# A change to a kernel

A Trainium2 kernel in Tile. Each change is traced through the code before it is run; then its result is given, and at the end why.

## The inputs

From the reference program:

~~~python
D_MODEL = 1024
BATCH = 1
SEQ = 256
DEPTH = 2
N_MIXERS = 2
N_A = (DEPTH + 1) // N_MIXERS
N_B = DEPTH // N_MIXERS
S5_WIDTH = D_MODEL
S5_GROUP = 16
S5_GROUPS = S5_WIDTH // S5_GROUP
S5_STATE = 64
S5_CHUNK = 128
S5_DT_MIN = 1e-3
S5_DT_MAX = 1e-1
N_HEADS = 8
HEAD_DIM = D_MODEL // N_HEADS
ATTN_WIDTH = N_HEADS * HEAD_DIM
MOBA_BLOCK = 256
MOBA_TOPK = 3
Q_BLOCK = 128
ROPE_THETA = 500000.0
ROT_DIM = HEAD_DIM // 4
D_FF = 2816
MACARON_WEIGHT = 0.5
EPS = 1e-6
kernel_name = 'hybrid_s5_moba_macaron'
_drawn_inputs = setup_inputs
def setup_inputs(seed: int = 0) -> dict:
    key = jax.random.key(seed)
    ks = jax.random.split(key, 24)
    f32 = jnp.float32
    nrm = lambda k, shape, scale: jax.random.normal(k, shape, f32) * scale
    x = nrm(ks[0], (BATCH, SEQ, D_MODEL), 1.0)
    ffn_norm = 1.0 + nrm(ks[1], (DEPTH, 2, D_MODEL), 0.02)
    ffn_w_gate = nrm(ks[2], (DEPTH, 2, D_MODEL, D_FF), D_MODEL ** -0.5)
    ffn_w_up = nrm(ks[3], (DEPTH, 2, D_MODEL, D_FF), D_MODEL ** -0.5)
    ffn_w_down = nrm(ks[4], (DEPTH, 2, D_FF, D_MODEL), D_FF ** -0.5)
    mix_norm = 1.0 + nrm(ks[5], (DEPTH, D_MODEL), 0.02)
    s5_w_in = nrm(ks[6], (N_A, D_MODEL, S5_WIDTH), D_MODEL ** -0.5)
    s5_a_re = -0.5 + nrm(ks[7], (N_A, S5_GROUPS, S5_STATE), 0.01)
    s5_a_im = math.pi * jnp.arange(S5_STATE, dtype=f32)[None, None, :] + nrm(ks[8], (N_A, S5_GROUPS, S5_STATE), 0.01)
    s5_log_dt = jax.random.uniform(ks[9], (N_A, S5_GROUPS), f32, math.log(S5_DT_MIN), math.log(S5_DT_MAX))
    s5_b_re = nrm(ks[10], (N_A, S5_GROUPS, S5_STATE, S5_GROUP), (2 * S5_GROUP) ** -0.5)
    s5_b_im = nrm(ks[11], (N_A, S5_GROUPS, S5_STATE, S5_GROUP), (2 * S5_GROUP) ** -0.5)
    s5_c_re = nrm(ks[12], (N_A, S5_GROUPS, S5_GROUP, S5_STATE), S5_STATE ** -0.5)
    s5_c_im = nrm(ks[13], (N_A, S5_GROUPS, S5_GROUP, S5_STATE), S5_STATE ** -0.5)
    s5_d = nrm(ks[14], (N_A, S5_WIDTH), 1.0)
    s5_w_glu = nrm(ks[15], (N_A, S5_WIDTH, S5_WIDTH), S5_WIDTH ** -0.5)
    s5_w_out = nrm(ks[16], (N_A, S5_WIDTH, D_MODEL), S5_WIDTH ** -0.5)
    moba_w_qkv = nrm(ks[17], (N_B, D_MODEL, 3 * ATTN_WIDTH), D_MODEL ** -0.5)
    moba_q_norm = 1.0 + nrm(ks[18], (N_B, HEAD_DIM), 0.02)
    moba_k_norm = 1.0 + nrm(ks[19], (N_B, HEAD_DIM), 0.02)
    moba_w_out = nrm(ks[20], (N_B, ATTN_WIDTH, D_MODEL), ATTN_WIDTH ** -0.5)
    return {'x': x, 'ffn_norm': ffn_norm, 'ffn_w_gate': ffn_w_gate, 'ffn_w_up': ffn_w_up,
            'ffn_w_down': ffn_w_down, 'mix_norm': mix_norm, 's5_w_in': s5_w_in,
            's5_a_re': s5_a_re, 's5_a_im': s5_a_im, 's5_log_dt': s5_log_dt,
            's5_b_re': s5_b_re, 's5_b_im': s5_b_im, 's5_c_re': s5_c_re, 's5_c_im': s5_c_im,
            's5_d': s5_d, 's5_w_glu': s5_w_glu, 's5_w_out': s5_w_out,
            'moba_w_qkv': moba_w_qkv, 'moba_q_norm': moba_q_norm, 'moba_k_norm': moba_k_norm,
            'moba_w_out': moba_w_out}
def setup_inputs(seed=0):
    import zlib
    import numpy as np
    out = dict(_drawn_inputs(seed))
    spreads = {}
    factors = {'ffn_norm': 3.451,
     'mix_norm': 5.563,
     's5_a_re': 8.0,
     's5_b_re': 2.82,
     's5_b_im': 2.855,
     's5_c_re': 2.825,
     's5_c_im': 2.855,
     'moba_q_norm': 8.0,
     'moba_k_norm': 8.0}
    for name, (base, spread) in spreads.items():
        noise = np.random.default_rng([zlib.crc32(name.encode()), seed]).standard_normal(out[name].shape)
        drawn = base * np.exp(spread * noise) if base else spread * noise
        out[name] = __import__('jax').numpy.asarray(drawn.astype(out[name].dtype))
    for name, factor in factors.items():
        out[name] = (out[name] * factor).astype(out[name].dtype)
    return out
~~~

## The kernel

This version passes the check below. Parts that the changes do not touch are left out, as marked.

~~~python
import math
from contextlib import ExitStack
import numpy as np
import concourse.bass as bass
import concourse.tile as tile
from concourse import mybir
from concourse._compat import with_exitstack
F32 = mybir.dt.float32
F32R = mybir.dt.float32r
AF = mybir.ActivationFunctionType
OP = mybir.AluOpType
AX = mybir.AxisListType
# ... lines 13 to 27 left out
class Stream:
# ... lines 29 to 84 left out
    def pump(self, n=1):
        while n > 0 and self.can() and self.old(self.halves[self.ns][0]):
            self.split()
            n -= 1
    def get(self, u, i):
        s = self.first[u] + i
        while self.ns <= s:
            assert self.can(), (s, self.ns, self.nd)
            self.split()
        return self.hl[s][:2]
    def release(self, u, i):
        s = self.first[u] + i
        self.slots.append(self.hl.pop(s)[2])
@with_exitstack
def trunk_kernel(ctx: ExitStack, tc, x, ffn_norm, ffn_w_gate, ffn_w_up, ffn_w_down, mix_norm,
# ... lines 100 to 108 left out
    sp = ctx.enter_context(tc.tile_pool(name="small", bufs=2))
    fp = ctx.enter_context(tc.tile_pool(name="ffn", bufs=2))
    pp = ctx.enter_context(tc.tile_pool(name="ps", bufs=1, space=bass.MemoryType.PSUM))
    dp = ctx.enter_context(tc.tile_pool(name="scratch", bufs=1, space=bass.MemoryType.DRAM))
    def psM():
        return pp.tile([128, 512], F32, name="pM", tag="M", bufs=2)
    def psR():
        return pp.tile([128, 512], F32, name="pR", tag="R", bufs=2)
    def psA(i):
        return pp.tile([128, 512], F32, name=f"pA{i}", tag=f"A{i}", bufs=1)
    mm = nc.tensor.matmul
    NB = 8
# ... lines 121 to 125 left out
    where = {}
    GAIN = {"f00": None, "f01": 8, "f10": 16, "f11": 24, "s5": 32, "moba": 40}
    def add(key, load, gains=None):
        where[key] = len(units)
# ... lines 130 to 132 left out
        def f(t):
            v = t.rearrange("p (k c) -> p k c", c=512)
            cs = slice(j * 256, (j + 1) * 256)
            for k in range(0, 4, step):
                if ahead:
                    ahead.pop(0)()
                r = slice(a * 512 + k * 128, a * 512 + (k + step) * 128)
                for o, w in ((0, ffn_w_gate), (256, ffn_w_up)):
                    nc.sync.dma_start(v[:, k:k + step, o:o + 256],
                                      w[l, i, r, cs].rearrange("(k p) c -> p k c", p=128))
        return f
    def ld_rows(w, r0):
        def f(t):
            nc.sync.dma_start(t.rearrange("p (k c) -> p k c", c=1024),
                              w[r0:r0 + 256, :].rearrange("(k p) c -> p k c", p=128))
        return f
    def ld_cols(w, r0, c0):
        def f(t):
            nc.sync.dma_start(t.rearrange("p (k c) -> p k c", c=512),
                              w[r0:r0 + 512, c0:c0 + 512].rearrange("(k p) c -> p k c", p=128))
# ... lines 153 to 162 left out
        for nh in range(2):
# ... lines 164 to 190 left out
    ident = cst[:, 0:128]
# ... lines 192 to 224 left out
    st = Stream(nc, units, rp, hp)
    gT = cp.tile([128, 48], F32, name="gT")
    st.gT = gT
    def gains():
        ps = psR()
        nc.tensor.transpose(ps[:, 0:32], gn, ident[0:32, 0:32])
# ... lines 231 to 234 left out
    def more_gains():
        ps = psR()
        nc.tensor.transpose(ps[:, 0:16], gm2, ident[0:16, 0:16])
        nc.vector.tensor_copy(gT[:, 32:48], ps[:, 0:16])
    X = {}
    XP = [xp]
    Rr = {}
    def rsq(o, v, n):
# ... lines 243 to 246 left out
        nc.gpsimd.tensor_scalar(e, e, -0.5, 1.5, op0=OP.mult, op1=OP.add)
# ... lines 248 to 255 left out
    def prep(t, n, ph, sq=True):
        if (ph, "x") not in X:
            X.clear()
            X[ph, "x"] = True
            X["h"], X["l"] = home(XP[0], ph)
        hh = h[t][:, n * 512:(n + 1) * 512]
        ps = psR()
        pv = ps.rearrange("p (k c) -> p k c", c=128)
        for k in range(4):
            nc.tensor.transpose(pv[:, k, :], hh[:, k * 128:(k + 1) * 128], ident)
        xh, xl = (X[p][:, n * 4:n * 4 + 4, t * 128:t * 128 + 128] for p in "hl")
        nc.scalar.activation(xh, pv, AF.Copy)
        nc.vector.tensor_tensor(xl, pv, xh.bitcast(F32), op=OP.subtract)
        if sq:
            squares(t, n)
    def squares(t, n):
# ... lines 272 to 276 left out
        if n == 1:
            v = sp.tile([128, 1], F32, name="ms", tag="ms", bufs=4)
            nc.gpsimd.tensor_tensor(v, SS[t][:, 0:1], SS[t][:, 1:2], op=OP.add)
            nc.gpsimd.tensor_scalar(v, v, 1.0 / D, EPS, op0=OP.mult, op1=OP.add)
            r = sp.tile([128, 1], F32, name="rr", tag="rr", bufs=4)
            rsq(r, v, 1)
            Rr[t] = r
    RP = [None]
    def diag_of_r():
        for t in range(2):
            Rr["diag", t] = RP[0].tile([128, 128], F32, name="rdiag", tag="rdiag", bufs=2)
            nc.vector.tensor_scalar(Rr["diag", t], ident, Rr[t], None, op0=OP.mult)
    def rows_of_r():
        ps = psR()
        for t in range(2):
            mm(ps[:, t * 128:(t + 1) * 128], ones, Rr["diag", t], start=True, stop=True)
        Rr["row"] = RP[0].tile([128, 256], F32, name="rrow", tag="rrow", bufs=1)
        nc.vector.tensor_copy(Rr["row"], ps[:, 0:256])
    def finish(t, n, acc, scale):
        hh = h[t][:, n * 512:(n + 1) * 512]
        nc.vector.scalar_tensor_tensor(hh, acc, scale, hh, op0=OP.mult, op1=OP.add)
    def boundary(nxt, parts, acc, scale, mid=None, pumps=()):
        if nxt is not None and nxt[0] == "f":
            order = [(0, 0), (1, 0), (0, 1), (1, 1)]
        else:
            order = [(0, 0), (0, 1), (1, 0), (1, 1)]
        for i in range(2):
            for part in parts[:-1]:
                part(*order[i])
            if mid is not None and i == 0:
                mid()
        for i, (t, n) in enumerate(order):
            for part in parts[-1:] if i < 2 else parts:
                part(t, n)
            finish(t, n, acc[2 * t + n], scale)
            if nxt is None:
                store(t, n)
            elif i:
                prep(*order[i - 1], nxt)
            if i in pumps:
                st.pump()
    def entry_hooks(ph):
        return {2: [lambda: prep(1, 1, ph)]}
    def mm3(o, xh, xl, wh, wl, start, stop):
        mm(o, xh, wh, start=start, stop=False)
        mm(o, xh, wl, start=False, stop=False)
        mm(o, xl, wh, start=False, stop=stop)
    def product(o, t, uA, uB, hooks, pumps=(1, 5)):
        for k in range(8):
            for f in hooks.get(k, ()):
                f()
            u = (uA, uB)[k // 4]
            wh, wl = st.get(u, (k % 4) // 2)
            c = slice((k % 2) * 512, (k % 2) * 512 + 512)
            ts = slice(t * 128, t * 128 + 128)
            mm3(o, X["h"][:, k, ts], X["l"][:, k, ts], wh[:, c], wl[:, c], k == 0, k == 7)
            if k % 2:
                if k in pumps:
                    st.pump()
                if t == 1:
                    st.release(u, (k % 4) // 2)
    def bank_mm(acc, t, n, lh, ll, u, kks, first, last, tail=1):
        for kk in kks:
            wh, wl = st.get(u, kk)
            c = slice(n * 512, n * 512 + 512)
            xh, xl = (a[:, kk, t * 128:t * 128 + 128] for a in (lh, ll))
            o, stop = acc[2 * t + n], last and kk == kks[-1]
            mm(o, xh, wh[:, c], start=first and kk == kks[0], stop=False)
            mm(o, xh, wl[:, c], start=False, stop=False)
            w = 512 // tail
            for a in range(0, 512, w):
                mm(o[:, a:a + w], xl, wh[:, n * 512 + a:n * 512 + a + w], start=False, stop=stop)
# ... lines 349 to 354 left out
    def ffn(tag, nxt, hooks, fill, to_rows, to_columns):
        V = nc.vector
        acc = [None] * 4
        AT, AC = {}, {}
        def gu(j, t, hooks):
            us = [where[tag, "g", j, a] for a in range(2)]
            ps = psM()
            ts = slice(t * 128, t * 128 + 128)
            for k in range(8):
                for fn in hooks.get(k, ()):
                    fn()
                fill(0.7)
                wh, wl = st.get(us[k // 4], (k % 4) // 2)
                c = slice((k % 2) * 512, (k % 2) * 512 + 512)
                mm3(ps, X["h"][:, k, ts], X["l"][:, k, ts], wh[:, c], wl[:, c], k == 0, k == 7)
                if k % 2:
                    if k < 7 and (j, t, k) != (L, 1, 5):
                        st.pump()
                    if t == 1:
                        st.release(us[k // 4], (k % 4) // 2)
            gated(j, t, ps)
        def gu0():
            us = [where[tag, "g", 0, a] for a in range(2)]
            pt = [psA(2 * t) for t in range(2)]
            for q in range(4):
                u = us[q // 2]
                for t in range(2):
                    for f in hooks.get((q, t), ()):
                        f()
                    ts = slice(t * 128, t * 128 + 128)
                    fill(1.4)
                    wh, wl = st.get(u, q % 2)
                    for i, (part, w) in enumerate((("h", wh), ("l", wh), ("h", wl))):
                        for k in range(2):
                            mm(pt[t], X[part][:, 2 * q + k, ts], w[:, k * 512:k * 512 + 512],
                               start=q + i + k == 0, stop=q + i + k == 6)
                st.release(u, q % 2)
            return pt
        def gated(j, t, ps, pumps=1):
            sg = fp.tile([128, 512], F32, name="sg", tag="gr", bufs=2)[:, 0:256]
            nc.scalar.activation(sg, ps[:, 0:256], AF.Silu, scale=Rr[t])
            if (j, t) != (L, 1):
                st.pump(pumps)
            AC[t] = fp.tile([128, 256], F32, name="act", bufs=2)
            V.scalar_tensor_tensor(AC[t], ps[:, 256:512], Rr[t], sg, op0=OP.mult, op1=OP.mult)
        def tr(j, t):
            if t == 0:
                AT[j] = []
                for i, n in enumerate(("ah", "al")):
                    o = AO[2 * i + j % 2]
                    a2 = fp.tile([128, 640], F32R, name=n, bufs=2)
                    AT[j].append(a2[:, o:o + 512].rearrange("p (f c) -> p f c", c=256))
            ps = psR()
            pv = ps[:, 0:256].rearrange("p (f c) -> p f c", c=128)
            a = AC.pop(t)
            for f in range(2):
                nc.tensor.transpose(pv[:, f, :], a[:, f * 128:(f + 1) * 128], ident)
            ah, al = (x[:, :, t * 128:t * 128 + 128] for x in AT[j])
            nc.scalar.activation(ah, pv, AF.Copy)
            V.tensor_tensor(al, pv, ah.bitcast(F32), op=OP.subtract)
        def dn(j, f):
            u = where[tag, "d", j]
            for t in range(2):
                for n in range(2):
                    if j == 0 and f == 0:
                        acc[2 * t + n] = psA(2 * t + n)
                    bank_mm(acc, t, n, *AT[j], u, [f], j == 0 and f == 0, False)
                    fill(0.7)
                if t == 1:
                    st.release(u, f)
                st.pump()
# ... lines 426 to 437 left out
        def part(j, f):
            return lambda t, n: bank_mm(acc, t, n, *AT[j], where[tag, "d", j], [f], False, (j, f) == (L, 1))
        boundary(nxt, [part(L - 1, 1), part(L, 0), part(L, 1)], acc, 0.5, lambda: tr(L, 1))
        st.release(where[tag, "d", L - 1], 1)
        for i in range(2):
            st.release(where[tag, "d", L], i)
    def ffn_w(tag, nxt, entry):
        V = nc.vector
        acc = [None] * 4
        AT = {}
        def gu(j, f, hooks):
            us = [where[tag, "g", j, a] for a in range(2)]
            ps = psM()
            for k in range(8):
                for fn in hooks.get(k, ()):
                    fn()
                wh, wl = st.get(us[k // 4], (k % 4) // 2)
                xh, xl = X["h"][:, k, :], X["l"][:, k, :]
                for i in range(2):
                    c = (k % 2) * 512 + i * 256 + f * 128
                    o = ps[:, i * 256:(i + 1) * 256]
                    a, b = wh[:, c:c + 128], wl[:, c:c + 128]
                    mm(o, a, xh, start=k == 0 and i == 0, stop=False, skip_group_check=True)
                    mm(o, a, xl, start=False, stop=False, skip_group_check=True)
                    mm(o, b, xh, start=False, stop=k == 7, skip_group_check=True)
                if k % 2:
                    if k < 7 and (j, f, k) not in ((0, 0, 1), (L, 1, 5)):
                        st.pump()
                    if f == 1:
                        st.release(us[k // 4], (k % 4) // 2)
            return ps
        def act(j, f, ps):
            gr = fp.tile([128, 2, 256], F32, name="gr", bufs=2)
            V.tensor_tensor(gr, ps.rearrange("p (i c) -> p i c", i=2),
                            Rr["row"][:, None, :].to_broadcast([128, 2, 256]), op=OP.mult)
            sg = fp.tile([128, 256], F32, name="sg", bufs=1)
            nc.scalar.activation(sg, gr[:, 0, :], AF.Silu)
            if (j, f) != (L, 1):
                st.pump()
            a = fp.tile([128, 256], F32, name="act", bufs=2)
            V.tensor_tensor(a, gr[:, 1, :], sg, op=OP.mult)
            if f == 0:
                AT[j] = []
                for i, n in enumerate(("ah", "al")):
                    o = AO[2 * i + j % 2]
                    a2 = fp.tile([128, 640], F32R, name=n, bufs=2)
                    AT[j].append(a2[:, o:o + 512].rearrange("p (f c) -> p f c", c=256))
            ah, al = (x[:, f, :] for x in AT[j])
            nc.scalar.activation(ah, a, AF.Copy)
            V.tensor_tensor(al, a, ah.bitcast(F32), op=OP.subtract)
        def dn(j, f):
            u = where[tag, "d", j]
            for t in range(2):
                for n in range(2):
                    if j == 0 and f == 0:
                        acc[2 * t + n] = psA(2 * t + n)
                    bank_mm(acc, t, n, *AT[j], u, [f], j == 0 and f == 0, False, 2 if t + n == 2 else 1)
                if t == 1:
                    st.release(u, f)
                st.pump()
        L = NJ - 1
        for j in range(NJ):
            if j == 0:
                hooks = {}
                for k, fn in zip((0, 0, 2, 3, 4), (lambda: None, lambda: None, diag_of_r, lambda: warm(AF.Silu), rows_of_r)):
                    hooks.setdefault(k, []).append(fn)
                p0 = gu(0, 0, entry)
                hooks[4].append(lambda: act(0, 0, p0))
                p1 = gu(0, 1, hooks)
# ... lines 507 to 513 left out
        def part(j, f):
            return lambda t, n: bank_mm(acc, t, n, *AT[j], where[tag, "d", j], [f], False, (j, f) == (L, 1))
        boundary(nxt, [part(L - 1, 1), part(L, 0), part(L, 1)], acc, 0.5)
        st.release(where[tag, "d", L - 1], 1)
        for i in range(2):
            st.release(where[tag, "d", L], i)
    def tables(tp):
        V, P = nc.vector, nc.gpsimd
# ... lines 522 to 525 left out
        def ts(o, a, s1, s2, op0, op1, eng=V):
# ... lines 527 to 531 left out
        TT = T("tt", 2, 4, 4, 2, 16)
# ... lines 533 to 555 left out
        ps = psR()
        nc.tensor.transpose(ps[:, 0:32], scn[:, 0, :], ident[0:32, 0:32])
        nc.tensor.transpose(ps[:, 32:64], scn[:, 1, :], ident[0:32, 0:32])
        nc.tensor.transpose(ps[:, 64:96], dtb.rearrange("q g p -> q (g p)"), ident[0:32, 0:32])
# ... lines 560 to 562 left out
        i2 = ident[0:32, 0:32].rearrange("p (g n) -> p g n", g=2)
        V.reduce_sum(gm, i2, axis=AX.X)
        i16 = tp.tile([32, 16], F32, name="i16")
        P.tensor_tensor(i16, i2[:, 0], i2[:, 1], op=OP.add)
# ... lines 567 to 572 left out
        nc.scalar.activation(rho, are, AF.Exp, scale=4.0)
        yield
        ps = psR()
        nc.tensor.transpose(ps[0:32, 0:32], dnat, ident[0:32, 0:32])
# ... lines 577 to 586 left out
        def e_init(hf):
            qs = slice(16 * hf, 16 * hf + 16)
# ... lines 589 to 592 left out
        def e_step(m, q0=0, nq=16, part=None):
# ... lines 594 to 600 left out
            if part != 0:
                tt(o[:, 0], u[:, 0], v[:, 1], OP.subtract)
                tt(o[:, 1], u[:, 1], v[:, 0], OP.add)
# ... lines 604 to 610 left out
        pt(den, e0, e1, OP.add)
        pt(aim, ai, dt, OP.mult)
        pts(q, aim, 1.0 / TWO_PI, OP.mult, MAGIC, OP.add)
        pts(q, q, MAGIC, OP.subtract)
# ... lines 615 to 617 left out
        for k, c in enumerate((c1, c2, c3)):
            pts(e0, q, c, OP.mult)
            pt(y, y if k else aim, e0, OP.subtract)
        pts(y, y, 0.5, OP.mult)
        pt(y2, y, y, OP.mult)
        for k, n in enumerate(range(15, 1, -2)):
            if k:
                pt(sc, sc, cf7[:, k, :, None].to_broadcast([128, 2, 32]), OP.add)
# ... lines 626 to 628 left out
        pts(sc, sc, 1.0, OP.add)
        pt(sn, sn, y, OP.mult)
        rden = T("rden", 32)
        def dbl(s_o, c_o, s_i, c_i):
# ... lines 633 to 635 left out
            pts(c_o, e1, -2.0, OP.mult, 1.0, OP.add)
# ... lines 637 to 646 left out
        def cm(o, x, y):
            pt(u2, lt[:, :, :, x], lt[:, None, 0, :, y].to_broadcast([128, 2, 32]), OP.mult)
            pt(w2, lt[:, :, :, x], lt[:, None, 1, :, y].to_broadcast([128, 2, 32]), OP.mult)
            pt(lt[:, 0, :, o], u2[:, 0], w2[:, 1], OP.subtract)
            pt(lt[:, 1, :, o], u2[:, 1], w2[:, 0], OP.add)
# ... lines 652 to 655 left out
        pts(y, lr, -1.0, OP.add)
        pt(e0, y, ar, OP.mult)
        pt(e1, li, ai, OP.mult)
        pt(e0, e0, e1, OP.add)
# ... lines 660 to 662 left out
        pt(e0, e0, e1, OP.subtract)
# ... lines 664 to 683 left out
        def b_all(k):
# ... lines 685 to 688 left out
            else:
                u, v = (z.rearrange("p (i b x) -> p i b x", b=8, i=2) for z in (z0, z1))
                o = cb.rearrange("p b m i q n -> p b m i (q n)")[:, :, 1]
                tt(o[:, :, 0], u[:, 0], v[:, 1], OP.subtract)
                tt(o[:, :, 1], u[:, 1], v[:, 0], OP.subtract)
        def c_tr(i, a):
            ps = psR()
            for b in range(4):
                nc.tensor.transpose(ps[0:64, b * 128:(b + 1) * 128], cn[:, i, 4 * a + b, :], ident)
            pv = ps[0:64].rearrange("p (b q g n) -> p b q g n", b=4, g=2, n=16)
            for g in range(2):
                nc.scalar.activation(cb[g * 64:(g + 1) * 64, 4 * a:4 * a + 4, 0, i], pv[:, :, :, g, :], AF.Copy)
        HALF = [slice(0, 64), slice(64, 128)]
# ... lines 702 to 706 left out
        def sums(b, i):
# ... lines 708 to 713 left out
            tt(ZC[b][:, :, i, :, 16:80], x, y, (OP.subtract, OP.add)[i])
        def spread(b):
            d_diag(b)
            tv, mv = (o.rearrange("p i q s g n -> p (i q) s g n") for o in (TT, MPs[b % 2]))
            zv = ZC[b].rearrange("p m i q (s n) -> p m (i q) s n", n=16)
            for g, r in enumerate(HALF):
                nc.scalar.activation(tv[r, :, :, g, :], zv[r, 0, :, 1:5], AF.Copy)
                nc.scalar.activation(mv[r, :, :, g, :], zv[r, 1, :, 1:5], AF.Copy)
# ... lines 722 to 724 left out
        def t1_tab(b, i):
            t1 = tp.tile([128, 4, 128], F32, name="t1", tag="n0", bufs=2)
            ps = psR()
            for q4 in range(4):
                nc.tensor.transpose(ps[:, q4 * 128:(q4 + 1) * 128],
                                    MPs[b % 2][:, i, q4].rearrange("p s g n -> p (s g n)"), ident)
            nc.scalar.activation(t1.rearrange("p q c -> p (q c)"), ps, AF.Copy)
            nc.gpsimd.dma_start(dA[b][:, i * 512:(i + 1) * 512], t1.rearrange("p q c -> p (q c)"))
# ... lines 733 to 737 left out
        def t3_tab(b):
            t3 = t3s[b % 2]
            ps = psR()
            zc = ZC.pop(b)
            pk = ps[0:32, 0:256].rearrange("p (q t c) -> p q t c", q=4, c=16)
            for qq in range(4):
                for i in range(2):
                    mm(ps[0:32, qq * 64:(qq + 1) * 64], MPs[b % 2][:, i, qq, 3].rearrange("p g n -> p (g n)"),
                       zc[:, 0, i, qq, 0:64], start=qq == 0 and i == 0, stop=False, skip_group_check=True)
            mm(pk[:, :, 0, :], ident[0:32, 0:32], DG.pop(b), start=False, stop=True, skip_group_check=True)
            tv = t3.rearrange("p q t (g c) -> p q t g c", c=16)
            for s in range(4):
                for g in range(2):
                    nc.scalar.activation(tv[32 * s:32 * s + 32, :, s:4, g, :], pk[:, :, 0:4 - s, :], AF.Identity,
                                         scale=gm[:, g:g + 1])
            nc.gpsimd.dma_start(dB[b][:, 1024:1536], t3.rearrange("p q t c -> p (q t c)"))
        work = []
        def add_e(hf, b=None):
            at = E_AT
            for i, (c, f) in enumerate(((0.6, (e_init, hf)), (0.5, (e_step, 1)), (0.6, (e_step, 2)), (0.8, (e_step, 4)),
                         (1.4, (e_step, 8)), (1.3, (e_step, 16, 0, 16, 0)), (0.9, (e_step, 16, 0, 16, 1)),
                         (1.3, (e_step, 32, 0, 8, 0)), (0.9, (e_step, 32, 0, 8, 1)),
                         (1.3, (e_step, 32, 8, 8, 0)), (0.9, (e_step, 32, 8, 8, 1)), (0.0, (e_store, hf)))):
                if b is not None and i == 3:
                    add_spread(b)
                work.append((c, at, f, (), -4))
        def add_spread(b):
            work.append((0.0, B_AT, (spread, b), [(t3_tab, b), (t1_tab, b, 0), (t1_tab, b, 1)], 3 * (b - 1)))
        add_e(0)
        for k, w in enumerate((1.2, 1.2, 1.4)):
            work.append((w, B_AT, (b_all, k), (), -4))
        for b in range(NB):
            for w, f in ((1.2, (muls, b, 0)), (None, b - 1), (1.2, (muls, b, 1)), (0.7, (sums, b, 0)), (0.7, (sums, b, 1))):
                if w is not None:
                    work.append((w, B_AT, f, (), 0))
                elif b:
                    add_spread(b - 1)
        add_e(1, NB - 1)
        later = [(C_AT + 1.4 * k, c_tr) + divmod(k, 2) for k in range(4)]
        done = [-4]
        dma = list(zip(LOADS, loads))
        credit, then = 0.0, slot[0]
        while work or later or dma:
            now = slot[0]
            credit, then = min(credit + DENSE * (now - then), 1.5), now
            while dma and dma[0][0] <= now:
                dma.pop(0)[1]()
            if later and later[0][0] <= now:
                f = later.pop(0)
                f[1](*f[2:])
                done[0] += 1
            while work and work[0][1] <= now and credit >= work[0][0] and done[0] >= work[0][4]:
                w, _, f, pe, _ = work.pop(0)
                f[0](*f[1:])
                credit -= w
                t = max([now + LAG] + [a[0] + PACE for a in later])
                later += [(t + PACE * k,) + a for k, a in enumerate(pe)]
# ... lines 795 to 808 stand in the diff
        nc.sync.dma_start(TE[b], dE[b // 4].rearrange("p (i q c) -> p i q c", i=2, c=65)[:, :, (b % 4) * 4:(b % 4) * 4 + 4])
    def ld_b(b):
        TB[b] = LP[0].tile([128, 1536], F32, name="TB", bufs=3)
        nc.sync.dma_start(TB[b], dB[b])
    def s5(nxt, entry):
        V, P = nc.vector, nc.gpsimd
# ... lines 815 to 845 stand in the diff
            pv = [wp.tile([128, 2, 4, 64], F32, name=f"pv{i}", bufs=1) for i in range(2)]
            zi = wp.tile([128, 2, 4, 65], F32, name="zi", bufs=1)
            zo = wp.tile([128, 2, 4, 65], F32, name="zo", bufs=2)
            hr = wp.tile([128, 2, 4, 64], F32, name="hr", bufs=2)
            def bc(a, lo):
                return a[:, :, :, lo:lo + 64].to_broadcast([128, 2, 4, 64])
# ... lines 852 to 859 stand in the diff
                                     zi[:, i].rearrange("p q c -> p (q c)"), 0.0, op0=OP.mult, op1=OP.add)
            z = zo[:, :, :, 0:64]
            P.tensor_tensor(pv[0], z, bc(ec, 0), op=OP.mult)
            P.tensor_tensor(pv[1], z, bc(es, 0), op=OP.mult)
# ... lines 864 to 876 stand in the diff
                ld_e(b + 2)
        def y_out(b):
            tb = TB.pop(b)
            v2 = tb[:, 0:1024].rearrange("p (i q c) -> p i q c", i=2, c=128)
# ... lines 881 to 910 stand in the diff
                for i in range(4):
                    acc[i] = psA(i)
            gh, gl = GT["h"][:, b, :], GT["l"][:, b, :]
            wh, wl = st.get(u, b % 2)
            for o in os:
                d = acc[o // 2][:, (o % 2) * 256:(o % 2) * 256 + 256]
                c = slice(o * 128, o * 128 + 128)
                mm(d, wh[:, c], gh, start=b == 0 and o % 2 == 0, stop=False, skip_group_check=True)
                mm(d, wh[:, c], gl, start=False, stop=False, skip_group_check=True)
# ... lines 920 to 926 stand in the diff
            nc.scalar.activation(sg, acc[i].rearrange("p (a c) -> p a c", a=2), AF.Sigmoid)
            g = gf[i]
            V.tensor_tensor(g, g, sg, op=OP.mult)
            gh, gl = (GT[p][:, 2 * i:2 * i + 2, :] for p in "hl")
            V.tensor_copy(gh, g)
            V.tensor_tensor(gl, g, gh.bitcast(F32), op=OP.subtract)
        def so(b, t, n, last=False):
            u = where["so", b]
            if b == 0:
# ... lines 936 to 967 stand in the diff
            gate(i)
        for b in range(2):
            for t in range(2):
                for n in range(2):
                    so(b, t, n)
                if t == 1:
                    for i in range(2):
                        st.release(where["so", b], i)
                st.pump(2 - b * t)
        boundary(nxt, [lambda t, n: so(2, t, n), lambda t, n: so(3, t, n, True)], acc, 1.0, pumps=(1, 2))
        for b in (2, 3):
            for i in range(2):
                st.release(where["so", b], i)
        XP[0] = xp
    def moba(nxt):
        V, P = nc.vector, nc.gpsimd
        SCL = 128 ** -0.5
        with tc.tile_pool(name="moba", bufs=1) as wp:
            gq = wp.tile([128, 2, 128], F32, name="gq")
            for i, g in enumerate((moba_q_norm, moba_k_norm)):
                nc.sync.dma_start(gq[:, i, :], bass.AP(tensor=g.tensor, offset=g.offset,
                                                       ap=[[0, 128], [1, 128]]))
            vs = [wp.tile([128, D], F32, name=f"vs{t}") for t in range(2)]
            oa = wp.tile([128, 4224], F32R, name="oa")
            oh, ol = (oa[:, OO + 2048 * i:OO + 2048 * i + 2048].rearrange("p (k c) -> p k c", c=256)
                      for i in range(2))
            qkT, QS, QN, SC, PR, PT = {}, {}, {}, {}, {}, {}
            def chunk(kind, hh, t, hooks):
                uA, uB = where[kind, hh, 0], where[kind, hh, 1]
                ps = psM()
                product(ps, t, uA, uB, hooks)
                if kind == "v":
                    nc.scalar.activation(vs[t][:, hh * 512:(hh + 1) * 512], ps, AF.Identity, scale=Rr[t])
                    return
                qs = fp.tile([128, 512], F32, name="qs", tag="gr", bufs=2)
                nc.scalar.activation(qs, ps, AF.Identity, scale=Rr[t])
                ss = wp.tile([128, 4], F32, name="qss", bufs=2)
                sq = wp.tile([128, 128], F32, name="qsq", bufs=1)
                for i in range(4):
                    nc.scalar.activation(sq, qs[:, i * 128:(i + 1) * 128], AF.Square, accum_out=ss[:, i:i + 1])
                P.tensor_scalar(ss, ss, 1.0 / 128, EPS, op0=OP.mult, op1=OP.add)
                rs = wp.tile([128, 4], F32, name="qrs", bufs=2)
                rsq(rs, ss, 4)
                QS[kind, hh, t] = (qs, rs)
            def rope(kind, hh, t):
                qs, rs = QS.pop((kind, hh, t))
                qn = wp.tile([128, 4, 128], F32, name="qn", bufs=2)
# ... lines 1015 to 1021 left out
                m = [wp.tile([128, 4, 16], F32, name=f"rp{i}", bufs=1) for i in range(4)]
# ... lines 1023 to 1026 left out
                V.tensor_tensor(x1, m[0], m[1], op=OP.subtract)
                V.tensor_tensor(x2, m[2], m[3], op=OP.add)
                QN[kind, hh, t] = qn
            def qk_tr(kind, hh, t):
                if t == 0:
                    qkT[kind, hh] = wp.tile([128, 4, 256], F32, name=kind + "T", bufs=2)
                qn = QN.pop((kind, hh, t))
                ps = psR()
                pv = ps.rearrange("p (i c) -> p i c", c=128)
                for i in range(4):
                    nc.tensor.transpose(pv[:, i, :], qn[:, i, :], ident)
                nc.scalar.activation(qkT[kind, hh][:, :, t * 128:(t + 1) * 128], pv, AF.Copy)
            def scores(hd):
                hh, i = divmod(hd, 4)
                q, k = qkT["q", hh], qkT["k", hh]
                ps = psA(i)
                mm(ps[:, 0:128], q[:, i, 0:128], k[:, i, 0:128], start=True, stop=True)
                mm(ps[:, 128:384], q[:, i, 128:256], k[:, i, 0:256], start=True, stop=True)
                dv = ps.rearrange("p (a c) -> p a c", c=256)[:, :, 0:128]
                V.tensor_tensor(dv, dv, cmask[:, None, :].to_broadcast([128, 2, 128]), op=OP.add)
                mx = wp.tile([128, 2], F32, name="mx", bufs=3)
                V.reduce_max(mx[:, 0:1], ps[:, 0:128], axis=AX.X)
                V.reduce_max(mx[:, 1:2], ps[:, 128:384], axis=AX.X)
                V.tensor_scalar(mx, mx, -SCL, None, op0=OP.mult)
                SC[hd] = (ps, mx)
            def expo(hd):
                ps, mx = SC.pop(hd)
                pr = wp.tile([128, 384], F32, name="pr", bufs=4)
                sm = wp.tile([128, 2], F32, name="sm", bufs=4)
                nc.scalar.activation(pr[:, 0:128], ps[:, 0:128], AF.Exp, bias=mx[:, 0:1], scale=SCL,
                                     accum_out=sm[:, 0:1])
                nc.scalar.activation(pr[:, 128:384], ps[:, 128:384], AF.Exp, bias=mx[:, 1:2], scale=SCL,
# ... lines 1059 to 1065 left out
            def p_tr(hd):
                pr, _ = PR.pop(hd)
                ps = psR()
                for i in range(3):
                    nc.tensor.transpose(ps[:, i * 128:(i + 1) * 128], pr[:, i * 128:(i + 1) * 128], ident)
                PT[hd] = wp.tile([128, 384], F32, name="pT", bufs=7)
                nc.scalar.activation(PT[hd], ps[:, 0:384], AF.Copy)
            def p_v(hd):
                p = PT.pop(hd)
                ps = psR()
                c = slice(hd * 128, hd * 128 + 128)
                mm(ps[:, 0:256], vs[0][:, c], p[:, 0:256], start=True, stop=False)
                mm(ps[:, 128:256], vs[1][:, c], p[:, 256:384], start=False, stop=True)
                nc.scalar.activation(oh[:, hd, :], ps[:, 0:256], AF.Copy)
                V.tensor_tensor(ol[:, hd, :], ps[:, 0:256], oh[:, hd, :].bitcast(F32), op=OP.subtract)
            plan = {}
            def at(slot, fn, *a):
                plan.setdefault(divmod(slot, 4), []).append(lambda: fn(*a))
# ... lines 1084 to 1093 left out
            for i, (kind, hh, t) in enumerate(prods):
                hooks = {2 * s + 1: plan.get((i, s), []) for s in range(4)}
                if i == 0:
                    hooks.update(entry_hooks("moba"))
                chunk(kind, hh, t, hooks)
            acc = [None] * 4
            def mo(b, t, n, last=False):
                u = where["mo", b]
                if b == 0:
                    acc[2 * t + n] = psA(2 * t + n)
                bank_mm(acc, t, n, oh[:, 2 * b:2 * b + 2, :], ol[:, 2 * b:2 * b + 2, :], u, [0, 1], b == 0, last)
            for b in range(2):
                for t in range(2):
                    for n in range(2):
                        mo(b, t, n)
                    if t == 1:
                        for i in range(2):
                            st.release(where["mo", b], i)
                    for fn in plan.get((12, 2 * b + t), []):
# ... lines 1113 to 1115 left out
                    st.pump(2)
            boundary(nxt, [lambda t, n: mo(2, t, n), lambda t, n: mo(3, t, n, True)], acc, 1.0)
            for b in (2, 3):
                for i in range(2):
                    st.release(where["mo", b], i)
    pre = []
    tab = tables(tabp) if "s5" in phases else iter(())
# ... lines 1123 to 1127 left out
    st.clock = clock
    for u in range(RAW):
        st.issued[u] = -100.0
    def fill(dt):
# ... lines 1132 to 1134 left out
        while extra and slot[0] > extra[0][0]:
            extra.pop(0)[1]()
    def quarter(q, mid=lambda: None):
        if not X:
            X[phases[0], "x"] = True
            X["h"], X["l"] = home(XP[0], phases[0])
        pv = [psA(1 + 2 * k)[:, 0:256] for k in range(2)]
        for k in range(2):
            for t in range(2):
                c = (2 * q + k) * 128
                nc.tensor.transpose(pv[k][:, t * 128:(t + 1) * 128].rearrange("p (s i) -> p i s", s=4),
                                    xn[t][:, c:c + 128], ident)
            if k == 0:
                mid()
        for k in range(2):
            g = gT[:, 2 * q + k:2 * q + k + 1]
            xh, xl = (X[p][:, 2 * q + k, :] for p in "hl")
            nc.scalar.activation(xh, pv[k], AF.Identity, scale=g)
            nc.vector.scalar_tensor_tensor(xl, pv[k], g, xh.bitcast(F32), op0=OP.mult, op1=OP.subtract)
    def busy(n):
        ps = psR()
        for _ in range(n):
            mm(ps[:, 0:128], ones, ones, start=True, stop=True)
    ss4 = sp.tile([128, 2, 2], F32, name="ss4", tag="ss4", bufs=1)
    v2, rn, r2 = (sp.tile([128, 2], F32, name=n, tag=n, bufs=1) for n in ("ms2", "rn2", "rr2"))
# ... lines 1160 to 1163 left out
    def factors():
        nc.gpsimd.tensor_tensor(v2, ss4[:, :, 0], ss4[:, :, 1], op=OP.add)
        nc.gpsimd.tensor_scalar(v2, v2, 1.0 / D, EPS, op0=OP.mult, op1=OP.add)
        rsq(rn, v2, 2)
        st.slots.append(HB - 1)
    def to_rows():
        ps = psR()
        nc.tensor.transpose(ps[0:2, 0:128], rn, ident)
        rT.append(sp.tile([128, 256], F32, name="rT", tag="sq", bufs=1)[0:2, 0:128])
        nc.vector.tensor_copy(rT[0].rearrange("p (s i) -> p s i", s=4), ps[0:2, 0:128].rearrange("p (i s) -> p s i", s=4))
    def to_columns():
        ps = psR()
        nc.tensor.transpose(ps[:, 0:2], rT[0], ident[0:2, 0:2])
        nc.vector.tensor_copy(r2, ps[:, 0:2])
        for t in range(2):
            Rr[t] = r2[:, t:t + 1]
# ... lines 1180 to 1182 left out
    ps = psR()
    for a in ("h",) * 4 + ("l",) * 7:
        mm(ps[:, 0:256], X[a][:, 1, 0:128], X["h"][:, 1, :], start=True, stop=True)
    st.pump()
    next(tab, None)
    square(0, 0)
    first = {(0, 1): [st.pump, lambda: next(tab, None), lambda: quarter(1), lambda: square(1, 0)],
             (1, 0): [lambda: next(tab, None), lambda: quarter(2), st.pump, lambda: square(0, 1)],
             (1, 1): pre,
             (2, 0): [lambda: quarter(3), st.pump, lambda: square(1, 1), factors],
             (3, 0): [st.pump], (3, 1): [st.pump, lambda: warm(AF.Silu)]}
    for i, ph in enumerate(phases):
        nxt = phases[i + 1] if i + 1 < len(phases) else None
        if ph[0] == "f":
            if i:
                with tc.tile_pool(name="rows", bufs=1) as RP[0]:
                    ffn_w(ph, nxt, entry_hooks(ph))
            else:
                ffn(ph, nxt, first, fill, to_rows, to_columns)
            if i and phases[i - 1] == "s5":
                xstack.close()
        else:
            if ph == "s5":
# ... lines 1206 to 1208 left out
                s5(nxt, i > 0)
            else:
                moba(nxt)
def host_consts():
# ... lines 1213 to 1216 left out
    c[:, 128:256] = np.where(pos[None, :] <= pos[:, None], 0.0, NEG).astype(np.float32)
# ... lines 1218 to 1246 left out
~~~

## The check

Each version is built for the chip and then run in the instruction-level simulator with its race detector on. The run must end, and the outputs must be finite and agree with the reference within bounds. A version can fail by a data race, a semaphore race, a deadlock, NaN or inf, wrong values, a read of memory that it has not written, or a refusal by the build. The simulator fills memory that was never written with NaN and refuses most reads of bytes that still belong to an earlier tile. Tile gives a tile its slot at its first write; tiles of one tag take their slots in the order in which the code first writes them, while other ready work may be reordered; a deadlock over slots is found when the kernel is built.

## Change 1, to the kernel above

~~~diff
--- before.py
+++ after.py
@@ -795,14 +795,15 @@
             yield
         tstack.close()
         LP.append(lstack.enter_context(tc.tile_pool(name="load", bufs=3)))
-        for b in range(3):
+        for b in range(4):
             ld_a(b)
-            ld_e(b)
+            if b < 3:
+                ld_e(b)
         for b in range(3):
             ld_b(b)
     LP, TA, TE, TB = [], {}, {}, {}
     def ld_a(b):
-        TA[b] = LP[0].tile([128, 1024], F32, name="TA", bufs=3)
+        TA[b] = LP[0].tile([128, 1024], F32, name="TA", bufs=4)
         nc.sync.dma_start(TA[b], dA[b])
     def ld_e(b):
         TE[b] = LP[0].tile([128, 2, 4, 65], F32, name="TE", bufs=3)
@@ -815,31 +816,56 @@
         wstack = ExitStack()
         wp = wstack.enter_context(tc.tile_pool(name="s5", bufs=1))
         S, H = {}, {}
-        GT, GS = {}, {}
+        GT, YG = {}, {}
         acc = [None] * 4
         U = wp.tile([128, 32, 2, 32], F32, name="U")
         gf = [fp.tile([128, 640], F32, name="gf", tag=("ah", "al")[i // 2], bufs=2)[:, 0:512]
               .rearrange("p (f c) -> p f c", c=256) for i in range(4)]
-        def w_in(nh, t, hooks, pumps=(1, 5)):
-            uA, uB = where["win", nh, 0], where["win", nh, 1]
+        def w_in(c0, w, t, hooks, pumps=(1, 5)):
+            nh, cc = divmod(c0, 512)
+            us = [where["win", nh, a] for a in range(2)]
             ps = psM()
-            product(ps, t, uA, uB, hooks, pumps)
-            us = wp.tile([128, 512], F32, name="us", bufs=1)
-            nc.scalar.activation(us, ps, AF.Identity, scale=Rr[t])
-            V.transpose(U[:, nh * 16:(nh + 1) * 16, t, :], us.rearrange("p (q c) -> p q c", c=32))
-        def t1(b):
-            tv = TA.pop(b).rearrange("p (i q c) -> p i q c", i=2, c=128)
-            ps = psA(b) if b < 4 else psM()
+            ts = slice(t * 128, t * 128 + 128)
+            for k in range(8):
+                for f in hooks.get(k, ()):
+                    f()
+                wh, wl = st.get(us[k // 4], (k % 4) // 2)
+                c = slice((k % 2) * 512 + cc, (k % 2) * 512 + cc + w)
+                mm3(ps[:, 0:w], X["h"][:, k, ts], X["l"][:, k, ts], wh[:, c], wl[:, c], k == 0, k == 7)
+                if k % 2:
+                    if t == 1 and cc + w == 512:
+                        st.release(us[k // 4], (k % 4) // 2)
+                    if k in pumps:
+                        st.pump()
+            un = wp.tile([128, 512], F32, name="un", bufs=1)[:, 0:w]
+            nc.scalar.activation(un, ps[:, 0:w], AF.Identity, scale=Rr[t])
+            V.transpose(U[:, c0 // 32:(c0 + w) // 32, t, :], un.rearrange("p (q c) -> p q c", c=32))
+        def t1h(b0, half):
+            bs = (b0, b0 + 1)
+            if half == 0:
+                for b in bs:
+                    S[b] = psA(b) if b < 4 else psM()
+            tv = [TA[b].rearrange("p (i q c) -> p i q c", i=2, c=128) for b in bs]
             for i in range(2):
                 for q in range(4):
                     c = i * 256 + q * 64
-                    mm(ps[:, c:c + 64], tv[:, i, q, :], U[:, 4 * b + q, :, :], start=True, stop=True)
-            S[b] = ps
+                    for j in range(4):
+                        x, g = j % 2, (j + j // 2) % 2
+                        r = half ^ x
+                        mm(S[bs[x]][g * 64:g * 64 + 64, c:c + 64], tv[x][r * 64:r * 64 + 64, i, q, g * 64:g * 64 + 64],
+                           U[r * 64:r * 64 + 64, 4 * bs[x] + q, :, :], start=half + i + q == 0, stop=half == 1,
+                           skip_group_check=True)
+            if half == 1:
+                for b in bs:
+                    del TA[b]
+                for b in bs:
+                    if b + 4 < NB:
+                        ld_a(b + 4)
         def rot(b):
             sv = S.pop(b).rearrange("p (i q c) -> p i q c", i=2, c=64)
             e = TE.pop(b)
             ec, es = (e[:, None, i] for i in range(2))
-            rh = wp.tile([128, 4, 65], F32, name="rh", bufs=2)
+            rh = wp.tile([128, 4, 65], F32, name="rh", bufs=1)
             V.memset(rh[:, :, 0:1], 0.0)
             nc.scalar.activation(rh[:, :, 1:65], rho[:, 4 * b:4 * b + 4, None].to_broadcast([128, 4, 64]), AF.Copy)
             wv = [fp.tile([128, 2, 4, 64], F32, name=f"wv{i}", tag="gr", bufs=2) for i in range(2)]
@@ -852,8 +878,8 @@
             V.memset(zi[:, :, :, 0:1], 0.0)
             V.tensor_tensor(wv[0], sv, bc(ec, 1), op=OP.mult)
             V.tensor_tensor(wv[1], sv, bc(es, 1), op=OP.mult)
-            V.tensor_tensor(zi[:, 0, :, 1:65], wv[0][:, 0], wv[1][:, 1], op=OP.subtract)
-            V.tensor_tensor(zi[:, 1, :, 1:65], wv[0][:, 1], wv[1][:, 0], op=OP.add)
+            V.scalar_tensor_tensor(zi[:, 0, :, 1:65], wv[0][:, 0], 1.0, wv[1][:, 1], op0=OP.mult, op1=OP.subtract)
+            V.scalar_tensor_tensor(zi[:, 1, :, 1:65], wv[0][:, 1], 1.0, wv[1][:, 0], op0=OP.mult, op1=OP.add)
             for i in range(2):
                 V.tensor_tensor_scan(zo[:, i].rearrange("p q c -> p (q c)"),
                                      rh.rearrange("p q c -> p (q c)"),
@@ -864,13 +890,6 @@
             P.tensor_tensor(hr[:, 0], pv[0][:, 0], pv[1][:, 1], op=OP.add)
             P.tensor_tensor(hr[:, 1], pv[0][:, 1], pv[1][:, 0], op=OP.subtract)
             H[b] = hr
-        def t1ld(b):
-            t1(b)
-            if b + 3 < NB:
-                ld_a(b + 3)
-        def t1rot(b):
-            t1ld(b)
-            rot_ld(b)
         def rot_ld(b):
             rot(b)
             if 0 < b < NB - 2:
@@ -881,30 +900,27 @@
             v3 = tb[:, 1024:1536].rearrange("p (q c) -> p q c", c=128)
             ps = psR()
             hr = H.pop(b)
-            for q in range(4):
-                o = ps[:, q * 64:(q + 1) * 64]
-                mm(o, v3[:, q, :], U[:, 4 * b + q, :, :], start=True, stop=False)
-                mm(o, v2[:, 0, q, :], hr[:, 0, q, :], start=False, stop=False)
-                mm(o, v2[:, 1, q, :], hr[:, 1, q, :], start=False, stop=True)
+            for t in range(2):
+                for x in range(3):
+                    for q in range(4):
+                        u, v = ((U[:, 4 * b + q, t, :], v3[:, q, :]) if x == 0 else
+                                (hr[:, x - 1, q, t * 32:t * 32 + 32], v2[:, x - 1, q, :]))
+                        mm(ps[q * 32:q * 32 + 32, t * 128:t * 128 + 128], u, v, start=x == 0, stop=x == 2,
+                           skip_group_check=True)
             if b + 3 < NB:
                 ld_b(b + 3)
-            yg = wp.tile([128, 4, 2, 32], F32, name="yg", bufs=1)
-            nc.scalar.activation(yg.rearrange("p q t c -> p (q t c)"), ps[:, 0:256], AF.Gelu_apprx_tanh)
-            gs = wp.tile([128, 2, 4, 32], F32, name="gs", bufs=2)
-            for t in range(2):
-                V.transpose(gs[:, t], yg[:, :, t, :])
-            GS[b] = gs
-        def g_tr(b):
-            ps = psR()
-            gs = GS.pop(b)
+            yg = fp.tile([128, 256], F32, name="yg", tag="act", bufs=2)
+            nc.scalar.activation(yg, ps[:, 0:256], AF.Gelu_apprx_tanh)
+            YG[b] = yg
+        def g_parts(b):
+            yg = YG.pop(b)
             if b == 0:
                 GT["h"], GT["l"] = home(xp, "g")
-            for t in range(2):
-                nc.tensor.transpose(ps[:, t * 128:(t + 1) * 128], gs[:, t].rearrange("p q c -> p (q c)"),
-                                    ident)
-            nc.scalar.activation(GT["h"][:, b, :], ps[:, 0:256], AF.Copy)
-            V.tensor_tensor(GT["l"][:, b, :], ps[:, 0:256], GT["h"][:, b, :].bitcast(F32), op=OP.subtract)
-            nc.scalar.activation(gf[b // 2][:, b % 2, :], ps[:, 0:256], AF.Copy)
+            g = gf[b // 2][:, b % 2, :]
+            V.transpose(g, yg)
+            nc.scalar.activation(GT["h"][:, b, :], g, AF.Copy)
+            V.scalar_tensor_tensor(GT["l"][:, b, :], g, 1.0, GT["h"][:, b, :].bitcast(F32),
+                                   op0=OP.mult, op1=OP.subtract)
         def glu(b, os=range(8)):
             u = where["glu", b // 2]
             if b == 0:
@@ -920,7 +936,7 @@
                 mm(d, wl[:, c], gh, start=False, stop=b == NB - 1, skip_group_check=True)
                 if o == 7:
                     st.release(u, b % 2)
-                if o == 3 and b < 5 or o == 7 and b in (3, 4) or o == 5 and b == 4:
+                if (b, o) in GP:
                     st.pump()
         def gate(i):
             sg = fp.tile([128, 2, 256], F32, name="sg", tag="gr", bufs=2)
@@ -936,32 +952,49 @@
                 acc[2 * t + n] = psA(2 * t + n)
             gh, gl = (GT[p][:, 2 * b:2 * b + 2, :] for p in "hl")
             bank_mm(acc, t, n, gh, gl, u, [0, 1], b == 0, last)
-        w_in(0, 0, entry_hooks("s5") if entry else {})
-        w_in(0, 1, {})
-        w_in(1, 0, {3: [lambda: t1rot(0)], 5: [lambda: t1rot(1)]})
-        w_in(1, 1, {1: [lambda: t1rot(2)], 4: [lambda: t1ld(3)]}, ())
+        GP = {(b, o) for b in range(6) for o in (3,)}
+        w_in(0, 256, 0, entry_hooks("s5") if entry else {}, ())
+        w_in(0, 256, 1, {}, ())
+        w_in(256, 256, 0, {5: [lambda: t1h(0, 0)], 7: [lambda: t1h(0, 1)]}, ())
+        w_in(256, 256, 1, {1: [lambda: rot_ld(0)]}, (5,))
+        w_in(512, 512, 0, {4: [lambda: t1h(2, 0)], 5: [lambda: t1h(2, 1), lambda: rot_ld(1)]}, (3, 7))
+        w_in(512, 512, 1, {1: [lambda: rot_ld(2)], 4: [lambda: y_out(0)], 6: [lambda: g_parts(0)]}, (3,))
         rot_ld(3)
-        y_out(0)
         y_out(1)
-        t1ld(4)
-        g_tr(0)
+        g_parts(1)
+        glu(0, range(2))
+        t1h(4, 0)
+        glu(0, range(2, 8))
+        t1h(4, 1)
         rot_ld(4)
         y_out(2)
-        g_tr(1)
-        t1rot(5)
-        for b in range(3, NB):
-            y_out(b)
-            glu(b - 3)
-            if b + 3 < NB:
-                t1rot(b + 3)
-            g_tr(b - 1)
+        g_parts(2)
+        glu(1)
+        rot_ld(5)
+        y_out(3)
+        g_parts(3)
+        glu(2, range(4))
+        t1h(6, 0)
+        glu(2, range(4, 8))
+        t1h(6, 1)
+        rot_ld(6)
+        y_out(4)
+        g_parts(4)
+        glu(3)
+        rot_ld(7)
+        y_out(5)
+        g_parts(5)
+        glu(4)
+        y_out(6)
+        g_parts(6)
+        glu(5)
+        y_out(7)
+        g_parts(7)
         wstack.close()
         lstack.close()
         XP[0] = xstack.enter_context(tc.tile_pool(name="xt2", bufs=1))
-        g_tr(7)
         st.pump(2)
         warm(AF.Sigmoid)
-        glu(5)
         for i in range(4):
             glu(6, (2 * i, 2 * i + 1))
             glu(7, (2 * i, 2 * i + 1))
~~~

### Trace

1. The hunks in order.
- Preload: `ld_a` for b = 0..3, `ld_e` for 0..2; tag `TA` goes from 3 to 4 slots.
- `w_in(c0, w, t)`: column ranges of 256 or 512 in `psM()`; `us` becomes `un`; writes `U[:, c0//32:(c0+w)//32, t, :]`.
- `t1` becomes `t1h(b0, half)`: 64×64 tiled matmuls into `S[b0]`, `S[b0+1]` (banks A0..A3, then tag M).
- `rot`: `rh` bufs 2 to 1; two `tensor_tensor` become `scalar_tensor_tensor` with scalar 1.0.
- `t1ld`, `t1rot` removed; `ld_a(b + 4)` moves into `t1h`.
- `y_out`: operands swapped, output by 32-partition quadrant in `psR()`; `yg` moves to `fp`, tag "act".
- `g_tr` becomes `g_parts`: VectorE transpose into `gf`, then `GT["h"]`, `GT["l"]`.
- `glu`: pumps come from `GP`.
- New schedule; `g_parts(7)` and `glu(5)` move ahead of `wstack.close()`.

2. Loads and space. `TA` grows by 4096 bytes a partition. Freed in the s5 pool: `yg` 1024, `gs` 2048, one `rh` 1040, together 4112. The total cannot be formed from the printed lines. `t1h(0,1)` loads TA 4, 5 and `t1h(2,1)` loads TA 6, 7, each after the last reader of the slot is issued. `rot_ld` runs 0..7 in order; TE 3 is loaded by `rot_ld(1)`, before `rot_ld(3)`.

3. `w_in`. Calls (0,256,t) use cc = 0 and release nothing. Calls (256,256,1) and (512,512,1) meet `cc + w == 512` and release the four halves of each nh once. U chunks 0:8 are written for both t by calls 1 and 2; `t1h(0,·)` in call 3 reads chunks 0..7. Chunks 8:16 are complete after call 4; `t1h(2,·)` in call 5 reads 8..15. `t1h(4,·)` and `t1h(6,·)` follow call 6. No read precedes its write. The slot count of `Stream` is left out, so the changed pumps cannot be counted.

4. `t1h` by hand. Half 0, with r = x: j=0 gives (x0,g0,r0), j=1 (x1,g1,r1), j=2 (x0,g1,r0), j=3 (x1,g0,r1). Half 1, with r = 1^x: (x0,g0,r1), (x1,g1,r0), (x0,g1,r1), (x1,g0,r0). Each (x, g) receives both row halves once, so the sum over 128 contraction rows is complete. `lhsT` and `rhs` both start at partition r·64, and the output at g·64 is the column tile.

5. Accumulation flags in `t1h`. `start=half + i + q == 0` is true for the four matmuls at c = 0, one per bank × partition half. The Trainium skill, "PSUM — Partial Sum Buffer", says such a start clears the written-bits of the bank on the quadrants written, and later groups on disjoint columns overwrite where the bit is clear. So c = 64..448 overwrite in half 0 and all columns add in half 1. Does a foreign start clear the bits between halves? For b0 = 0 and 2 only `mm3` into an M bank, or nothing, lies between. For b0 = 4, `glu(0, range(2,8))` starts banks A1..A3 while S4, S5 hold both M banks. For b0 = 6, `glu(2, range(4,8))` has no start. The bits survive.

6. Are two row tiles in one bank unordered? The same page warns that TensorE writes from different row tiles into one bank × quadrant collide unless software synchronises them. Within one half each bank sees one row tile only: bank x gets r = half ^ x. Across halves, bank `S[b0]` gets row tile 0 and then row tile 1 on the same quadrants and columns. Both are TensorE instructions on one queue. The last write to `S[b0]` in half 0 is j=2 of (i=1,q=3); the first in half 1 is j=0 of (0,0).

7. What lies between the halves, call by call.
- b0 = 0: hooks at k = 5 and k = 7; six full-array matmuls of `mm3` for k = 5, 6 lie between.
- b0 = 2: hooks at k = 4 and k = 5; three full-array matmuls of 512 columns, issued after the k = 4 hook.
- b0 = 4: `glu(0, range(2, 8))`, 18 full-array matmuls.
- b0 = 6: `glu(2, range(4, 8))`, 12 full-array matmuls.
The Trainium skill, "TensorE: Matmul & The Clock Gate", states that matmuls start and end in program order and that concurrency comes from tiles on distinct row or column groups. A matmul with K = 128, M = 128 holds every row group. It cannot overlap the half-0 tiles as a tile would, and the half-1 tiles come behind it. No semaphore is printed between the halves, so the separation rests on these matmuls alone. They are present in all four cases.

8. PSUM slots. Tag M, two slots, order of first writes: six `w_in` tiles, S4, S5, S6, S7. S4 and S5 wait for the `un` activations of calls 5 and 6, issued earlier. S6 and S7 need `rot_ld(4)` and `rot_ld(5)`, both written before `t1h(6,0)`. `glu(0, range(2))` takes `psA(0..3)` after `rot_ld(0..3)` have read S0..S3. On VectorE `rot(4)` needs `t1h(4,1)`, which waits behind `glu(0)`, which needs `g_parts(0)`, issued earlier. No cycle forms.

9. `y_out` flags. For t = 0, x = 0 starts quadrant q and x = 1, 2 add on columns 0:128. For t = 1 the start clears the bits of that quadrant but not the data, and the t = 0 group is already closed. All matmuls have K = 128, one row tile; the column tiles 0, 32, 64, 96 write disjoint quadrants. Columns 0:256 of all 128 partitions are written before the Gelu reads them.

10. `y_out` values. Old: out[m, (q,t,c)] with m = (s, ch), transposed by 32-blocks to `gs[(s,c), t, q, ch]`, then fully to [(q,ch), t·128 + s·32 + c]. New: `ps[(q,c), t·128 + s·32 + ch]`, since `lhsT` is `U[:, 4b+q, t, :]` with 32 columns c. `V.transpose(g, yg)` swaps within each 32×32 block and gives [(q,ch), t·128 + s·32 + c]. The layouts agree. `hr[..., t*32:t*32+32]` matches the old 64-column order (t, c).

11. `g_parts`. `g` is written by the transpose before ScalarE and VectorE read it. `GT["l"]` is g·1.0 − hi, with both inputs in SBUF from partition 0. `home(xp, "g")` is now taken inside call 6, while `X` is still read for k = 6, 7. The lines of `home` are left out. If it shares slots with `X`, the copy into `GT["h"]` waits for those matmuls, which need only X and weights. On ScalarE that copy precedes `un` of call 6, which waits on the same matmuls, so the order resolves.

12. Remaining tags. Tag "act" has two slots; each `yg` is read by `g_parts(b)` directly after `y_out(b)`. `hr` has two slots: `rot(2)` takes the slot of hr 0 and is written before `y_out(0)`, but only GpSimd waits there, and `y_out(0)` needs hr 0, TB 0 and U alone. `g_parts(0)` on VectorE follows `rot(2)`'s VectorE work, which needs `zo` of b = 0 freed by earlier GpSimd reads. `rh` with one slot is rewritten after the scans of the previous `rot`. The `scalar_tensor_tensor` forms compute (a·1.0) ∓ b, the old values. `GP` is bound before the first `glu`, and `glu(b)` always follows `g_parts(b)`.

13. Weighing. No fault is certain from the printed lines. The riskiest new access is the half-1 write of `t1h` into a bank that half 0 wrote from the other row tile. It is closed by the full-array matmuls between the hooks, thinnest at `{4: [t1h(2, 0)], 5: [t1h(2, 1), ...]}`. If queue order through them does not count as ordering, the failure would be a PSUM race. Lesser risks are the unseen `Stream` slot count and SBUF space. The forecast is a pass.

Verdict before the run: it passes the check (chance of passing: 62 in 100).

### Result

The version failed with a data race.

~~~text
PsumBankConflict: PSUM bank conflict (core 0): PE WRITE(pA0_2497) and the earlier PE WRITE(pA0_2497) both use PSUM bank 4, partitions 0-31, and nothing orders them: the earlier instruction is PE instruction #1141 and engine PE is only synchronized with PE instructions through #1097. PSUM collision: two Tensor Engine matmuls from different row tiles (stationary operands at SBUF partitions 0 and 64, tiling mode 64x64) write the same PSUM bank quadrant (partitions 0-63 and 0-63) without ordering. The PE array runs different row tiles of one tiling mode concurrently; on trn2 this is NRT error 1004 (PSUM_COLLISION) at 4 or more fp32 columns per matmul and silently wrong sums at 1-2 columns.
Prior Instruction I-2527 :  PE Matmult out=[dt.float32@pA0_2497_set+448:[[512, 64], [1, 64]]] in=[dt.float32@U_2401_set+192:[[2048, 64], [1, 64]], dt.float32@TA_2233_set+896:[[1024, 64], [1, 64]]] start_tensor_calc=False stop_tensor_calc=False tile_size=(64, 64) tile_position=(0, 0) 
Current Instruction I-2537 :  PE Matmult out=[dt.float32@pA0_2497_set:[[512, 64], [1, 64]]] in=[dt.float32@U_2401_set+131072:[[2048, 64], [1, 64]], dt.float32@TA_2233_set+65536:[[1024, 64], [1, 64]]] start_tensor_calc=False stop_tensor_calc=True tile_size=(64, 64) tile_position=(64, 0) 
~~~

## Trying a fix

The message names two TensorE writes to `pA0_2497`, `S[0]`. I-2527 is the last half-0 write there: `+448` is i = 1, q = 3, tile position (0, 0). I-2537 opens half 1 at column 0; its `TA` offset 65536 = 64 × 1024 puts it on row tile 64. The line `r = half ^ x` sends both row tiles into each bank. PE is synchronized only through #1097, while the earlier write is #1141. Steps 6 and 7 raised this pair, then wrongly accepted queue order through the full-array matmuls. A repair must supply a completion wait or an explicit drain between the halves, one that covers the half-0 writes of every bank. A VectorE read after half 0 does so and keeps the 64×64 tiles; placed in `t1h`, it serves all four pairs.

~~~diff
--- before.py
+++ after.py
@@ -856,4 +856,8 @@
                            U[r * 64:r * 64 + 64, 4 * bs[x] + q, :, :], start=half + i + q == 0, stop=half == 1,
                            skip_group_check=True)
+            if half == 0:
+                for b in bs:
+                    v = sp.tile([128, 1], F32, name="ms", tag="ms", bufs=4)
+                    V.reduce_max(v, S[b].rearrange("p (k c) -> p k c", c=64)[:, :, 0], axis=AX.X)
             if half == 1:
                 for b in bs:
~~~

The reduction reads one column of each of the eight blocks on all 128 partitions. It must wait for the half-0 matmuls of its bank, and the half-1 matmuls must wait for it, so PE gains a wait covering #1141. The read changes neither data nor written-bits. It reuses the tag `ms` and adds no space. Remaining risks are a refusal over the unread result or the partial-sum read, and a space, pump or numerical fault that the conflict hid. Chance of passing: 77 in 100.

The patched version read memory that it had not written, or went out of bounds.

~~~text
RuntimeError: Attempt to read data for psum tensor pA0_2982 (id: 113) accessed memory that's potentially conflicting with
  - pA0_2934 (line 118, id: 110)
~~~

### A second try, on top of the first

The first fault no longer shows; another that it hid now does. `glu` allocates all of `acc` whenever b is 0, and the change's schedule calls it twice for b = 0: `glu(0, range(2))`, then `glu(0, range(2, 8))`. The names agree: after `pA0_2934` come three more A tiles, six matmuls, two M tiles, 32 half-0 matmuls, two `ms` tiles and two reductions, 47 in all, so the next tile is `pA0_2982`. Columns o = 0 and 1 of b = 0 stay in the old tile. `glu(1)` then accumulates with `start` false into the new one, whose bytes still belong to the old. The four accumulators must be taken once and kept. `acc` begins as `[None] * 4`, so a test of `acc[0]` supplies that. The split calls at b = 6, 7 allocate nothing.

~~~diff
--- before.py
+++ after.py
@@ -928,5 +928,5 @@
         def glu(b, os=range(8)):
             u = where["glu", b // 2]
-            if b == 0:
+            if b == 0 and acc[0] is None:
                 for i in range(4):
                     acc[i] = psA(i)
~~~

The second call now keeps the tiles of the first, so each column of `acc` gets its b = 0 product before `glu(1)` adds to it. Banks A1 to A3 get their starts in the second call, and `t1h(4, 0)` uses tag M, so the split stays harmless. No tile is added. What remains is a later conflict or a wrong value in the part of the schedule that the simulator had not reached. Chance of passing: 83 in 100.

The patched version passed the check.

The run confirms both hunks together: the check, which stands in for a chip here, reports no conflict and right outputs. The patch cures both faults and keeps the 64×64 tiles. It gives up free issue of half 1, which now waits on VectorE. The first cause says "the last half-0 write there". I-2527 is last only on partitions 0-63; j = 2 then writes partitions 64-127 of that bank. The first try also says that a repair must supply a completion wait or an explicit drain. That holds for a repair that keeps both row tiles, in one tiling mode, on the same quadrants of one bank; full-array matmuls, as in the old `t1`, would need none.

## Why change 1 failed

The Trainium skill, "PSUM — Partial Sum Buffer", leaves it to software to synchronise different row tiles that write one bank. The old `t1` used full-array matmuls, so it had one row tile. A tile must be taken once for a whole accumulation; before the change each `glu(b)` with b below 6 was one call. On a chip a collision gives status 1004; whether the matmuls between the halves prevent it is unsettled.

The trace in hindsight. Step 7 went wrong in letting the separation rest on this: "It cannot overlap the half-0 tiles as a tile would, and the half-1 tiles come behind it." It took full-array matmuls in the queue for synchronization, although step 6 had cited the rule and step 7 itself noted that no semaphore lay between the halves. Step 13 repeats the error in "It is closed by the full-array matmuls between the hooks", though it names the PSUM race that would follow.

Steps 5 and 8 missed that `if b == 0:` holds in both `glu(0, range(2))` and `glu(0, range(2, 8))`, so the second call rebinds `acc[0]`. The first try did not look for this either, and its run showed it. The patched version takes the tiles once.

To carry over. When a change lets matmuls of different row tiles of one tiling mode write one PSUM bank and quadrant, in the same columns or not, look for a semaphore chain, such as another engine's read of that bank, or an explicit drain, between the last write of one row tile and the first write of the other. Other matmuls queued between them did not count as ordering in this check. When a change splits one call into two, look also for setup in the function, such as taking a tile, that now runs twice.
